# A change to a kernel

A Trainium2 kernel in Tile. Each change is traced through the code before it is run; then its result is given, and at the end why.

## The inputs

From the reference program:

~~~python
D_MODEL = 1024
BATCH = 1
SEQ = 256
DEPTH = 1
N_MIXERS = 4
NORM_EPS = 1e-6
GLA_HEADS = 4
GLA_DK = D_MODEL // 2
GLA_DV = D_MODEL
GLA_RANK = 16
GLA_TAU = 16.0
GLA_CHUNK = 64
GLA_IN = 2 * GLA_DK + 2 * GLA_DV + GLA_RANK
RWKV_HEAD = 64
RWKV_HEADS = D_MODEL // RWKV_HEAD
RWKV_DECAY_RANK = 64
RWKV_A_RANK = 64
RWKV_GATE_RANK = 128
RWKV_GN_EPS = 64e-5
RWKV_SHIFT_MIXES = 6
SB_HEADS = 16
SB_HEAD_DIM = D_MODEL // SB_HEADS
SB_BLOCK = 128
ML_HEADS = 4
ML_DK = D_MODEL // 2
ML_DV = D_MODEL
ML_CHUNK = 64
ML_IN = 2 * ML_DK + 2 * ML_DV + 2 * ML_HEADS
FFN_DIM = 2816
CONV_WIDTH = 3
ATT_HEADS = 8
ATT_HEAD_DIM = 128
KV_LATENT = 256
IDX_HEADS = 8
IDX_DIM = 64
TOPK_MAX = 256
Q_BLOCK = 128
ATT_SCALE = ATT_HEAD_DIM ** -0.5
INDEX_SCALE = (IDX_HEADS ** -0.5) * (IDX_DIM ** -0.5)
DN_HEADS = 8
DN_DK = 128
DN_DV = 128
CONV_WIDTH_2 = 4
CHUNK = 64
N_GROUPS = 4
EXPERTS_PER_GROUP = 8
N_EXPERTS = N_GROUPS * EXPERTS_PER_GROUP
EXPERT_TOPK = 2
EXPERT_FF = 512
MOE_BLOCK = 128
def setup_inputs(seed=0):
    out = dict(first_inputs(seed))
    for name, value in second_inputs(seed + 1).items():
        if name != "x":
            out[name + "_2"] = value
    return out
def setup_inputs(seed=0):
    import zlib
    import numpy as np
    out = dict(_drawn_inputs(seed))
    spreads = {}
    factors = {'l0_gla_out_norm': 2.958,
     'l0_norm2': 2.858,
     'l0_ffn_conv_b': 2.822,
     'b_ada_2': 3.515,
     'kv_norm_g_2': 7.494,
     'dn_norm_g_2': 31.643}
    for name, (base, spread) in spreads.items():
        noise = np.random.default_rng([zlib.crc32(name.encode()), seed]).standard_normal(out[name].shape)
        drawn = base * np.exp(spread * noise) if base else spread * noise
        out[name] = jnp.asarray(drawn.astype(out[name].dtype))
    for name, factor in factors.items():
        out[name] = (out[name] * factor).astype(out[name].dtype)
    return out
~~~

## The kernel

This version passes the check below. Parts that the changes do not touch are left out, as marked.

~~~python
import itertools
from contextlib import ExitStack
import numpy as np
import concourse.bass as bass
import concourse.tile as tile
from concourse import mybir
F32 = mybir.dt.float32
F32R = mybir.dt.float32r
I32 = mybir.dt.int32
AF = mybir.ActivationFunctionType
ALU = mybir.AluOpType
AX = mybir.AxisListType.X
PSUM = bass.MemoryType.PSUM
DRAM = bass.MemoryType.DRAM
T, D = 256, 1024
FF = 2816
NE = 32
CAP = 64
NRAW, NHI, NLO = 6, 4, 4
N_WO, N_UP, DN_ADA = 5, 4, range(18)
BIG = 1e30
ALPHA = float(2.0 ** 0.25)
ATT_SCALE = 128.0 ** -0.5
IDX_SCALE = (8.0 ** -0.5) * (64.0 ** -0.5)
C_COLS = {}
# ... lines 26 to 28 left out
    same = (s // 64) == (t // 64)
# ... lines 30 to 44 left out
    for tb in range(2):
# ... lines 46 to 56 left out
CONST = constants()
N_KEEP = C_COLS["u16"][0]
V_SIZES = [("gcw", 66), ("ucw", 66), ("gcb", 22), ("ucb", 22), ("cvw", 96), ("c", 8), ("bada", 48), ("fn", 8), ("lg", 8),
           ("lb", 8)]
V_COLS = {}
# ... lines 62 to 65 left out
V_N = _o
R_NAMES = ["norm1", "out_norm", "norm2", "ln_g1", "ln_b1"]
R_N = len(R_NAMES) * 1024
S_SIZES = [("kvg", 256), ("dng", 128), ("alog", 8), ("dtb", 8)]
S_COLS = {}
# ... lines 71 to 74 left out
S_N = _o
def build(tc, I, out, dbg=None):
    nc = tc.nc
    with ExitStack() as ctx:
        _build(ctx, tc, nc, I, out, dbg or {})
def _build(ctx, tc, nc, I, out, dbg):
    pe, act, dve, pool = nc.tensor, nc.scalar, nc.vector, nc.gpsimd
    keep = ctx.enter_context(tc.tile_pool(name="keep", bufs=1))
    wp = ctx.enter_context(tc.tile_pool(name="wp", bufs=3))
    resp = ctx.enter_context(tc.tile_pool(name="resp", bufs=2))
    xsp = ctx.enter_context(tc.tile_pool(name="xsp", bufs=1))
    smp = ctx.enter_context(tc.tile_pool(name="smp", bufs=4))
    pm = ctx.enter_context(tc.tile_pool(name="pm", bufs=4, space=PSUM))
    ps = ctx.enter_context(tc.tile_pool(name="ps", bufs=4, space=PSUM))
    dp = ctx.enter_context(tc.tile_pool(name="dp", bufs=1, space=DRAM))
    def tap(name, ap):
        if name in dbg:
            nc.sync.dma_start(out=dbg[name], in_=ap)
    def bank(pool_=None, name="bank"):
        p = ps if pool_ is None else pool_
        return p.tile([128, 512], F32, tag="b", name=name)
    xres = resp.tile([128, 2, 1024], F32, tag="res", name="xres")
    cst = keep.tile([128, N_KEEP], F32, name="cst")
    rstk = ExitStack()
    rp = rstk.enter_context(tc.tile_pool(name="early", bufs=1, side="right", reuse_waits="tile"))
    cst2 = rp.tile([128, CONST.shape[1] - N_KEEP], F32, name="cst2")
    junks = ExitStack()
    junkp = junks.enter_context(tc.tile_pool(name="junkp", bufs=2, side="right", reuse_waits="tile"))
    adas = ExitStack()
    adap = adas.enter_context(tc.tile_pool(name="ada", bufs=1))
    gla = ExitStack()
    gp = gla.enter_context(tc.tile_pool(reuse_waits="tile", name="gla", bufs=1))
    def g4(shape, name):
        return gp.tile([128] + list(shape), F32, tag="g4", name=name, bufs=8)
# ... lines 109 to 115 left out
    mhalf = keep.tile([128, 32], F32, name="mhalf")
    pool.memset(mhalf, -0.5)
    vec = rp.tile([128, V_N], F32, name="vec")
    svec = rp.tile([128, S_N], F32, name="svec")
    def C(n):
        o, s = C_COLS[n]
        return cst[:, o:o + s] if o < N_KEEP else cst2[:, o - N_KEEP:o - N_KEEP + s]
    def V(n):
        o, s = V_COLS[n]
        return vec[:, o:o + s]
    def SV(n):
        o, s = S_COLS[n]
        return svec[:, o:o + s]
    ident = C("ident")
    def row(n, pl, eng=None, **kw):
        r = pl.tile([128, 1024], F32, name="row_" + n, **kw)
        i = R_NAMES.index(n)
        (eng or pool).dma_start(out=r, in_=I["rows"][i * 1024:(i + 1) * 1024].partition_broadcast(128))
        return r
    lo_last, hi_last, raw_last = [None], [None], [None]
    pins = []
    def wload(src, kn, cn):
        raw = wp.tile([128, kn, cn], F32, tag="raw", name="raw", bufs=NRAW)
        raw_last[0] = nc.sync.dma_start(out=raw, in_=src).ins
        lo = wp.tile([128, kn, cn], F32R, tag="lo", name="wlo", bufs=NLO)
        hi = wp.tile([128, kn, cn], F32R, tag="hi", name="whi", bufs=NHI)
        with ExitStack() as st:
            if pins:
                for i in pins.pop(0):
                    st.enter_context(tc.issue_after(i))
            hi_last[0] = act.activation(out=hi, in_=raw, func=AF.Copy).ins
            lo_last[0] = dve.tensor_tensor(out=lo, in0=raw, in1=hi.bitcast(F32), op=ALU.subtract).ins
        return hi, lo
    def kslice(w, k0, kn, c0, cn):
        return w[k0 * 128:(k0 + kn) * 128, c0:c0 + cn].rearrange("(k p) n -> p k n", p=128)
    mm_last = [None]
    def mm3(o, ah, al, bh, bl, start, stop, **kw):
        pe.matmul(o, lhsT=ah, rhs=bh, start=start, stop=False, **kw)
        pe.matmul(o, lhsT=ah, rhs=bl, start=False, stop=False, **kw)
        mm_last[0] = pe.matmul(o, lhsT=al, rhs=bh, start=False, stop=stop, **kw).ins
# ... lines 156 to 169 left out
    def linA_(xs, w, K, c0, sink, head=1, tail=1, fine=1):
        xh, xl = xs
        KT = K // 128
        for ct in range(2):
            p = [bank(pm) for _ in range(2)]
            def part(tb, k0, kn, hi, lo, cs=slice(0, 512)):
                ts = slice(tb * 128, (tb + 1) * 128)
                for k in range(kn):
                    kk = k0 + k
                    mm3(p[tb][:, cs], xh[:, kk, ts], xl[:, kk, ts], hi[:, k, cs], lo[:, k, cs], kk == 0, kk == KT - 1, skip_group_check=fine > 1)
# ... lines 180 to 199 left out
    def turns(*gens):
        gens = list(gens)
        while gens:
            for g in list(gens):
                try:
                    next(g)
                    yield
                except StopIteration:
                    gens.remove(g)
    def run(*gens):
        for _ in turns(*gens):
            pass
    def linA(*a, **k):
        run(linA_(*a, **k))
    def linB(*a, **k):
        run(linB_(*a, **k))
    def xtile(slot, dt=F32, name="xt", shape=(8, 256)):
        return xsp.tile([128] + list(shape), dt, tag=f"x{slot}", name=name)
    def split_pair(h, l):
        return xtile(h, F32R, "xh"), xtile(l, F32R, "xl")
    def tsplit_block(src, tb, xs, scale=1.0, kqs=(0, 1)):
        xh, xl = xs
        for kq in kqs:
# ... lines 223 to 234 left out
    def rsqrt(ms, eps, n):
        a = smp.tile([128, n], F32, tag="rs_a", name="rs_a")
        r = smp.tile([128, n], F32, tag="rs_r", name="rs_r")
        dve.tensor_scalar(out=a, in0=ms, scalar1=eps, scalar2=None, op0=ALU.add)
        pool.tensor_tensor(out=r, in0=a, in1=mhalf[:, :n], op=ALU.pow)
        return r
    def junk():
        return junkp.tile([128, 516], F32, tag="junk", name="junk")
    def rms_stat(src, n, scale):
        if n <= 512:
            ms = smp.tile([128, 1], F32, tag="ms", name="ms")
            act.activation(out=junk()[:, :n], in_=src, func=AF.Square, scale=scale, accum_out=ms)
            return rsqrt(ms, 1e-6, 1)
        m2 = smp.tile([128, 2], F32, tag="ms2", name="ms2")
        for i in range(2):
            half_stat(m2, i, src[:, i * 512:(i + 1) * 512])
        return half_rms(m2)
    def half_stat(m2, i, src):
        act.activation(out=junk()[:, :512], in_=src, func=AF.Square, scale=1 / 32.0, accum_out=m2[:, i:i + 1])
    def half_rms(m2):
        a = smp.tile([128, 1], F32, tag="rs_a1", name="rs_a1")
        r = smp.tile([128, 1], F32, tag="rs_r1", name="rs_r1")
        dve.scalar_tensor_tensor(out=a, in0=m2[:, 0:1], scalar=1e-6, in1=m2[:, 1:2], op0=ALU.add, op1=ALU.add)
        pow_last[0] = pool.tensor_tensor(out=r, in0=a, in1=mhalf[:, :1], op=ALU.pow).ins
        return r
    xs1 = split_pair(0, 1)
    def norm_split(src, g, tmp, tb, xs, r):
        for c in range(2):
            cs = slice(c * 512, (c + 1) * 512)
            dve.scalar_tensor_tensor(out=tmp[:, cs], in0=src[:, cs], scalar=r, in1=g[c], op0=ALU.mult, op1=ALU.mult)
        return tsplit_block(tmp, tb, xs)
    n1h = n1[:, 0:512], n1[:, 512:1024]
    va = gp.tile([128, 2, 1024], F32, name="va")
    def sink_v(ct, tb, p):
        act.activation(out=va[:, tb, ct * 512:(ct + 1) * 512], in_=p, func=AF.Copy)
    gv = linA_(xs1, I["l0_gla_w_in"], 1024, 1024, sink_v, head=2)
    r1 = rms_stat(xres[:, 0], 1024, 1 / 32.0), rms_stat(xres[:, 1], 1024, 1 / 32.0)
    for tb in range(2):
# ... lines 273 to 279 left out
    condT = adap.tile([128, 8], F32, name="condT")
    ada_acc = {}
    modT = adap.tile([128, 6, 8], F32, name="modT")
    def ada(m, kk):
        raw = wp.tile([128, 1024], F32, tag="raw", name="raw_a", bufs=NRAW)
        nc.sync.dma_start(out=raw, in_=I["w_ada_2"][0][kk * 128:(kk + 1) * 128, m * 1024:(m + 1) * 1024])
        if kk == 0:
            ada_acc[m] = adap.tile([128, 1024], F32, tag="ada", name="ada_acc")
# ... lines 288 to 310 left out
    def adas_():
        while ada_todo:
            ada(*ada_todo.pop(0))
            yield
    ada_gen = adas_()
    def ada_with(g):
        for _ in g:
            next(ada_gen, None)
            yield
    rowscr = dp.tile([9, 1024], F32, name="rowscr")
    ro = adap.tile([128, 9, 8], F32, name="ro")
    gbt = keep.tile([128, 2, 8], F32, name="gbt")
    sh1_, sc1_, gt1_, sh2_, sc2_, gt2_ = (modT[:, m] for m in range(6))
    def rows_out(n0, n):
        p = bank()
        pe.transpose(p[0:n * 8, 0:128], ro[:, n0:n0 + n].rearrange("p n j -> p (n j)"), ident)
        oT = adap.tile([n * 8, 128], F32, name=f"oT{n0}")
        dve.tensor_copy(out=oT, in_=p[0:n * 8, 0:128])
        pool.dma_start(out=rowscr[n0:n0 + n].rearrange("n (j c) -> (n j) c", j=8), in_=oT)
    def rows_a():
        dve.scalar_tensor_tensor(out=ro[:, 0], in0=sc1_, scalar=1.0, in1=V("fn"), op0=ALU.add, op1=ALU.mult)
        dve.tensor_scalar(out=ro[:, 1], in0=V("fn"), scalar1=ALPHA, scalar2=None, op0=ALU.mult)
        dve.tensor_copy(out=ro[:, 2], in_=sh1_)
        rows_out(0, 3)
    def rows_b():
        dve.tensor_scalar(out=ro[:, 3], in0=gt1_, scalar1=1.0, scalar2=None, op0=ALU.add)
        dve.tensor_scalar(out=ro[:, 4], in0=gt2_, scalar1=1.0, scalar2=None, op0=ALU.add)
        dve.scalar_tensor_tensor(out=ro[:, 5], in0=sc2_, scalar=1.0, in1=V("lg"), op0=ALU.add, op1=ALU.mult)
        dve.scalar_tensor_tensor(out=ro[:, 6], in0=sc2_, scalar=1.0, in1=V("lb"), op0=ALU.add, op1=ALU.mult)
        dve.tensor_tensor(out=ro[:, 6], in0=ro[:, 6], in1=sh2_, op=ALU.add)
        dve.tensor_scalar(out=ro[:, 7], in0=V("lg"), scalar1=ALPHA, scalar2=None, op0=ALU.mult)
        dve.tensor_scalar(out=ro[:, 8], in0=V("lb"), scalar1=ALPHA, scalar2=None, op0=ALU.mult)
        dve.tensor_copy(out=gbt, in_=ro[:, 5:7])
        rows_out(3, 6)
    def spread(src, n, ct, p=None):
        more, p = p is not None, bank() if p is None else p
        for j in range(4):
            r = n * 8 + ct * 4 + j
            pe.matmul(p[:, j * 128:(j + 1) * 128], lhsT=ident[0:src.shape[0], r:r + 1].to_broadcast([src.shape[0], 128]), rhs=src,
                      start=not more or j == 0, stop=not more, skip_group_check=more)
        return p
    def spread_to(out, src, n):
        for ct in range(2):
            act.activation(out=out[:, ct * 512:(ct + 1) * 512], in_=spread(src, n, ct), func=AF.Copy)
        return out
    def scrow(src, name, pl, **kw):
        r = pl.tile([128, 1024], F32, name=name, **kw)
        pool.dma_start(out=r, in_=src.partition_broadcast(128))
        return r
    with gla:
        w = I["l0_gla_w_in"]
        wup = gp.tile([17, 512], F32, name="wup")
# ... lines 363 to 365 left out
        al = gp.tile([32, 256], F32, name="al")
# ... lines 367 to 369 left out
        def sink_q(ct, p):
            act.activation(out=qT[:, ct * 2:ct * 2 + 2], in_=p, func=AF.Copy, scale=128.0 ** -0.5)
        def sink_k(ct, p):
            hs = slice(ct * 2, ct * 2 + 2)
            act.activation(out=kT[:, hs], in_=p, func=AF.Copy)
            for t in (en, ed):
                dve.tensor_tensor(out=t[:, hs], in0=t[:, hs], in1=kT[:, hs], op=ALU.mult)
        def sink_r(ct, tb, p):
            s = slice(ct * 512, (ct + 1) * 512)
            g = gp.tile([128, 512], F32, tag="gr", name="gr", bufs=2)
            act.activation(out=g, in_=p, func=AF.Silu)
            dve.tensor_tensor(out=og[tb][:, s], in0=og[tb][:, s], in1=g, op=ALU.mult)
            if ct == 0:
                tsplit_block(og[tb], tb, xs2, kqs=(0,))
# ... lines 384 to 390 left out
        for tb in range(2):
# ... lines 392 to 395 left out
        for tb in range(2):
# ... lines 397 to 423 left out
        for _ in range(GR):
            next(gr)
        after = mm_last[0]
        scT = g4([2, 4, 128], "scT")
        ket = g4([2, 4, 128], "ket")
        for tb in range(2):
# ... lines 430 to 442 left out
        for _ in range(GR2):
            next(gr)
        after = mm_last[0]
        S = [None] * 4
        og = []
        for tb in range(2):
            og.append(g4([1024], "og"))
            for h in range(4):
# ... lines 451 to 454 left out
                for half in range(2):
# ... lines 456 to 460 left out
                    if n < 3:
                        sp = bank()[:, 0:256]
                        pe.matmul(sp, lhsT=ket[rs, tb, h], rhs=va[rs, tb, vs], start=True, stop=True)
                        sn = gp.tile([128, 256], F32, tag=f"S{h}", name=f"S{h}", bufs=2)
# ... lines 465 to 473 left out
        for tb in range(2):
            tsplit_block(og[tb], tb, xs2, kqs=(1,))
    x1 = resp.tile([128, 2, 1024], F32, tag="res", name="x1")
    def sink_res(xin, xout, m2, more=None):
        def f(ct, tb, p):
            s = slice(ct * 512, (ct + 1) * 512)
            dve.tensor_tensor(out=xout[:, tb, s], in0=p, in1=xin[:, tb, s], op=ALU.add)
            half_stat(m2[tb], ct, xout[:, tb, s])
            if more:
                more(tb, s)
        return f
    def ms2s():
        return [smp.tile([128, 2], F32, tag="ms2", name="ms2") for _ in range(2)]
    m2x1 = ms2s()
    scr = [[dp.tile([8 * 16512], F32, name=f"scr{i}{hg}") for hg in range(2)] for i in range(2)]
    xs3 = split_pair(0, 1)
    hst = ExitStack()
    hp_ = hst.enter_context(tc.tile_pool(reuse_waits="tile", name="hrow", bufs=1))
    with tc.tile_pool(reuse_waits="tile", name="ffn", bufs=2) as fp:
        n2 = row("norm2", fp, bufs=1)
        xn2 = [fp.tile([128, 1024], F32, tag="xn", name="xn2") for _ in range(2)]
        def gained(tb, s):
            if s.start == 0:
                dve.tensor_tensor(out=xn2[tb][:, s], in0=x1[:, tb, s], in1=n2[:, s], op=ALU.mult)
# ... lines 498 to 503 left out
        for tb in range(2):
# ... lines 505 to 515 left out
        hh = fp.tile([128, 22, 256], F32R, name="hh", bufs=1)
        hl = fp.tile([128, 22, 256], F32R, name="hl", bufs=1)
# ... lines 518 to 523 left out
        def conv(p, c, ch, cw, cb, o):
            wv = V(cw).rearrange("p (j c) -> p j c", j=3)
            act.activation(out=o, in_=p[:, c], func=AF.Identity, scale=wv[:, 2, ch:ch + 1], bias=V(cb)[:, ch:ch + 1])
            dve.scalar_tensor_tensor(out=o[:, 1:], in0=p[:, c, :255], scalar=wv[:, 1, ch:ch + 1], in1=o[:, 1:],
                                     op0=ALU.mult, op1=ALU.add)
            dve.scalar_tensor_tensor(out=o[:, 2:], in0=p[:, c, :254], scalar=wv[:, 0, ch:ch + 1], in1=o[:, 2:],
                                     op0=ALU.mult, op1=ALU.add)
        for i in range(11):
            gu = {}
            def sink(nm, cw, cb):
                def f(ct, p):
                    o = fp.tile([128, 2, 256], F32, tag=nm, name=nm)
                    for c in range(2):
                        conv(p, c, i * 2 + c, cw, cb, o[:, c])
                    gu[nm] = o
                return f
# ... lines 540 to 548 left out
        xp = resp.tile([128, 2, 1024], F32, tag="res", name="xp")
        h1 = [fp.tile([128, 1024], F32, tag="xn", name=f"h1{i}") for i in range(2)]
        m2xp = ms2s()
        def scaled(tb, s):
            dve.tensor_tensor(out=h1[tb][:, s], in0=xp[:, tb, s], in1=sc1[:, s], op=ALU.mult)
# ... lines 554 to 567 left out
        for tb in range(2):
# ... lines 569 to 576 left out
    def sink_z(ct, tb, p):
        zv = ytok[tb].rearrange("p (h t) -> p h t", h=8)[:, ct * 4:ct * 4 + 4]
        act.activation(out=zv, in_=h4(p), func=AF.Silu)
        pool.tensor_tensor(out=zv, in0=zv, in1=SV("dng")[:, None, :].to_broadcast([128, 4, 128]), op=ALU.mult)
    gz = linA_(xsh, w, 1024, 4952, sink_z, head=ZH)
    for _ in range(ZH):
        next(gz)
    x2 = xp
    with tc.issue_after(lo_last[0]):
        for tb in range(2):
# ... lines 587 to 591 left out
    dst = dstk.enter_context(tc.tile_pool(reuse_waits="tile", name="second", bufs=1))
    dnk = ExitStack()
    dnp = dnk.enter_context(tc.tile_pool(reuse_waits="tile", name="dn", bufs=1))
    sbc = ExitStack()
    sb = sbc.enter_context(tc.tile_pool(reuse_waits="tile", name="idx", bufs=1))
    def q4(shape=(128, 4, 256), name="q4", bufs=1):
        return sb.tile(list(shape), F32, tag=name, name=name, bufs=bufs)
    cqk = [dst.tile([128, 8, 256], F32, tag="cq", name="cqk0")]
    ytok = [dnp.tile([128, 1024], F32, name=f"ytok{i}") for i in range(2)]
    bc4 = lambda ap: ap[:, :, None].to_broadcast([128, 4, 128])
    mg = resp.tile([128, 2, 1024], F32, tag="res", name="mg")
    g1_ = dst.tile([128, 2, 1024], F32, name="g1_")
    def sink_g(t):
        def f(ct, tb, p):
            act.activation(out=t[:, tb, ct * 512:(ct + 1) * 512], in_=p, func=AF.Tanh, scale=0.5)
        return f
    def sink_b(t, fin):
        def f(ct, tb, p):
            g = t[:, tb, ct * 512:(ct + 1) * 512]
            dve.scalar_tensor_tensor(out=g, in0=g, scalar=1.0, in1=p, op0=ALU.add, op1=ALU.mult)
            if fin:
                dve.tensor_tensor(out=g, in0=g, in1=g1_[:, tb, ct * 512:(ct + 1) * 512], op=ALU.add)
        return f
    kidx = sb.tile([128, 256], F32, name="kidx")
    smT = sb.tile([128, 256], F32, name="smT")
    def sink_sm(ct, p):
        act.activation(out=kidx[0:64], in_=p[0:64, 0], func=AF.Copy)
        act.activation(out=smT[64:96], in_=p[64:96, 0], func=AF.Copy)
    linB(xsh, I["wsm"], 0, 128, sink_sm)
    pool.dma_start(out=kidx[64:128], in_=kidx[0:64])
    smt = sb.tile([128, 2, 24], F32, name="smt")
    p = bank()
    for tb in range(2):
# ... lines 625 to 631 left out
        for tb in range(2):
# ... lines 633 to 636 left out
    for tb in range(2):
        r = rms_stat(pv[:, tb], 256, 1 / 16.0)
        dve.scalar_tensor_tensor(out=kv[:, tb], in0=pv[:, tb], scalar=r, in1=SV("kvg"), op0=ALU.mult, op1=ALU.mult)
    kvh = dst.tile([128, 2, 256], F32R, name="kvh")
    kvl = dst.tile([128, 2, 256], F32R, name="kvl")
# ... lines 642 to 644 left out
        for tb in range(2):
# ... lines 646 to 650 left out
    wi = sb.tile([128, 2, 8], F32, name="wi")
    dve.tensor_scalar(out=wi, in0=smt[:, :, 0:8], scalar1=IDX_SCALE, scalar2=None, op0=ALU.mult)
    mb = []
    for tb in range(2):
        Sk = 128 * (tb + 1)
        acc = sb.tile([128, 256], F32, tag="iacc", name="iacc", bufs=2)
        for h in range(8):
# ... lines 658 to 660 left out
            rl = sb.tile([128, 256], F32, tag="rl", name="rl", bufs=3)
# ... lines 662 to 668 left out
        v0 = sb.tile([128, 256], F32, tag="tkv", name="tkv", bufs=2)
        v1 = sb.tile([128, 256], F32, tag="tkv", name="tkw", bufs=2)
# ... lines 671 to 674 left out
        for it in range(8):
            m8 = sb.tile([128, 8], F32, tag="m8", name="m8", bufs=2)
            dve.max(out=m8, in_=v0[:, :Sk])
            dve.match_replace(out=v0[:, :Sk], in_to_replace=m8, in_values=v0[:, :Sk], imm_value=-3e38)
        m = dst.tile([128, 256], F32, tag="mb", name="mb", bufs=2)
# ... lines 680 to 682 left out
    cqk.append(xtile(0, name="cqk1"))
    cvs = xtile(1, name="cvs")
    def dn_conv(hg, *others):
        cv = {"q": cqk[hg][:, 0:4], "k": cqk[hg][:, 4:8], "v": cvs[:, hg * 4:hg * 4 + 4]}
        ssq = smp.tile([128, 2, 2, 4], F32, tag="ssq", name="ssq", bufs=2)
        convs = []
        for i, (nm, base) in enumerate((("q", 0), ("k", 8), ("v", 16))):
# ... lines 690 to 714 left out
        def allc():
            for g in convs:
                yield from g
        return cv, ssq, turns(allc(), *others)
    def s16(name, n=8):
        return dst.tile([128, 2, n], F32, name=name)
    b8 = lambda ap: ap[:, None, :].to_broadcast([128, 2, 8])
    av, bv = smt[:, :, 8:16], smt[:, :, 16:24]
    za = sb.tile([128, 2, 8], F32, name="za")
    zb = sb.tile([128, 2, 8], F32, name="zb")
# ... lines 725 to 730 left out
    ea = sb.tile([128, 8], F32, name="ea")
# ... lines 732 to 734 left out
    be = s16("be")
# ... lines 736 to 738 left out
    GG = s16("GG", 16)
    p = bank()
    pv = p[:, 0:32].rearrange("p (t c) -> p t c", t=2)
    for tb in range(2):
# ... lines 743 to 745 left out
    G, GL = GG[:, :, 0:8], GG[:, :, 8:16]
# ... lines 747 to 751 left out
    wr = sb.tile([128, 8, 36], F32, name="wr")
    pool.dma_start(out=wr, in_=I["wr"].rearrange("(k p) n -> p k n", p=128))
    wgb = [keep.tile([128, 8, 36], F32, name="wg"), sb.tile([128, 8, 36], F32, name="wb")]
    wgs = sb.tile([128, 2, 36], F32, name="wgs")
    wst = keep.tile([128, 2, 36], F32, name="wst")
# ... lines 757 to 766 left out
    sb = sbc.enter_context(tc.tile_pool(reuse_waits="tile", name="dnb", bufs=1))
    def dtile(shape, name, bufs=1):
        return sb.tile([128] + list(shape), F32, tag=name, name=name, bufs=bufs)
    def turned(src):
        p = bank()
        for h in range(4):
            pe.transpose(h4(p)[:, h], src[:, h:h + 1].to_broadcast([128, 128]), ident)
        return p
    def dn_prep_a(hg, cv, ssq):
# ... lines 776 to 778 left out
        rqk = smp.tile([128, 2, 2, 4], F32, tag="rqk", name="rqk", bufs=2)
# ... lines 780 to 784 left out
        bk = smp.tile([128, 2, 4], F32, tag="bk", name="bk", bufs=2)
        kg = smp.tile([128, 2, 4], F32, tag="kg", name="kg", bufs=2)
        kt_ = smp.tile([128, 2, 4], F32, tag="kt", name="kt", bufs=2)
# ... lines 788 to 790 left out
        AT = dtile((2, 4, 128), "AT")
        qkT = dst.tile([128, 2, 4, 128], F32, tag="qkT", name="qkT", bufs=2)
        gl = smp.tile([128, 2, 4, 2], F32, tag="gl", name="gl", bufs=2)
        for tb in range(2):
# ... lines 795 to 824 left out
        W = dtile((512,), "am", 2)[0:64, 0:256].rearrange("p (a b) -> p a b", a=16)
# ... lines 826 to 834 left out
    def dn_prep_b(hg, d, others, n):
# ... lines 836 to 838 left out
        TT = dtile((2, 4, 128), "TT")
# ... lines 840 to 842 left out
        for tb in range(2):
# ... lines 844 to 853 left out
        for _ in itertools.islice(others, n):
            pass
        nwT = kbg
        for tb in range(2):
# ... lines 858 to 862 left out
        for l in (4, 5):
# ... lines 864 to 868 left out
            for tb in range(2):
                am = dtile((4, 128), "am", 2)
                pool.tensor_tensor(out=am, in0=AT[:, tb], in1=C(f"m{l}")[:, None, :].to_broadcast([128, 4, 128]), op=ALU.mult)
                X = dtile((4, 128), "X", 2)
# ... lines 873 to 878 left out
            for tb in range(2):
                X = Xs[tb]
# ... lines 881 to 889 left out
        for tb in range(2):
# ... lines 891 to 895 left out
    def dn_chunks(hg, d):
# ... lines 897 to 899 left out
        for n in range(4):
# ... lines 901 to 921 left out
            def inter(start):
                for h in range(4):
                    pe.matmul(pov[rs, h], lhsT=qd[:, h, n * 64:(n + 1) * 64], rhs=St[:, h], start=start and h == 0, stop=False, skip_group_check=True)
# ... lines 925 to 933 left out
            if half == 1:
# ... lines 935 to 938 left out
                ms = smp.tile([128, 4], F32, tag="ms4", name="ms4", bufs=2)
                dve.tensor_reduce(out=ms, in_=jv, op=ALU.add, axis=AX)
                dve.tensor_scalar(out=ms, in0=ms, scalar1=1 / 128.0, scalar2=1e-6, op0=ALU.mult, op1=ALU.add)
                rr = smp.tile([128, 4], F32, tag="rr4", name="rr4", bufs=2)
# ... lines 943 to 952 left out
    qa = dst.tile([128, 8, 256], F32, tag="cq", name="qa")
    def sink_qa(ct, p):
        act.activation(out=qa[:, ct * 2:ct * 2 + 2], in_=p, func=AF.Copy)
    kth, vat = [], []
    def kv_():
        wuk, wuv = (I[n][0].rearrange("h (k p) d -> p (h k) d", p=128) for n in ("w_uk_2", "w_uv_2"))
        for hp in range(4):
            if hp % 2 == 0:
                hi, lo = wload(wuk[:, hp * 4:hp * 4 + 8], 8, 128)
                kth.append(dst.tile([128, 4, 256], F32, tag="qkT", name="kth", bufs=2))
# ... lines 963 to 985 left out
    def more():
        yield from linA_(xsh, w, 1024, 7000, sink_g(g1_))
        yield from linB_(xsh, w, 0, 1024, sink_qa)
        yield from kv_()
# ... lines 990 to 994 left out
    for tb in range(2):
# ... lines 996 to 1001 left out
    pre = ctx.enter_context(tc.tile_pool(reuse_waits="tile", name="pre", bufs=1, side="right"))
    rowsT = pre.tile([48, 128], F32, name="rowsT")
    pool.dma_start(out=rowsT, in_=rowscr[3:9].rearrange("n (j c) -> (n j) c", j=8))
    sbc = ExitStack()
    sb = sbc.enter_context(tc.tile_pool(reuse_waits="tile", name="att", bufs=1))
# ... lines 1007 to 1009 left out
        for nm in ("w_gate_2", "w_up_2"):
# ... lines 1011 to 1048 left out
    def load(d, s):
        with tc.issue_after(piece_last[0]) if piece_last[0] else ExitStack():
            piece_last[0] = nc.sync.dma_start(out=d, in_=s).ins
    def wpiece(n=1):
        for _ in range(n):
# ... lines 1054 to 1059 left out
            if len(slot) == 2:
                parts = []
                for pl, tg, bf in slot:
                    pl = mp if pl == "pf" else pl
                    parts.append(pl.tile([128, 1024], F32, tag=tg, name="wmoe", bufs=bf))
            else:
                pl, tg, bf = slot
                pl = mp if pl == "pf" else pl
                t = pl.tile([128, 2048], F32, tag=tg, name="wmoe", bufs=bf)
# ... lines 1069 to 1081 left out
    yatt = xtile(1, F32R, "yatth"), sb.tile([128, 8, 256], F32R, name="yattl")
    def att_p(tb, hp):
# ... lines 1084 to 1093 left out
        mx = smp.tile([128, 2], F32, tag="mx", name="mx")
        dve.tensor_reduce(out=mx, in_=s, op=ALU.max, axis=AX)
        dve.tensor_scalar(out=mx, in0=mx, scalar1=-1.0, scalar2=None, op0=ALU.mult)
        sums = smp.tile([128, 2], F32, tag="sums", name="sums")
# ... lines 1098 to 1132 left out
    for _ in linA_(ydn, I["w_br_dn_2"][0], 1024, 0, sink_b(g1_, False)):
        if cnt[0] < NPE:
            wpiece()
    for i, _ in enumerate(linA_(yatt, I["w_br_att_2"][0], 1024, 0, sink_b(mg, True))):
# ... lines 1137 to 1142 left out
    mp = ctx2.enter_context(tc.tile_pool(reuse_waits="tile", name="moe", bufs=2))
    xsm = split_pair(1, 2)
    for tb in range(2):
        tsplit_block(mg[:, tb], tb, xsm, scale=0.5)
    gt1 = spread_to(mp.tile([128, 1024], F32, name="gt1", tag="xg", bufs=1), rowsT, 0)
    gbi = mp.tile([128, 2, 2, 4], F32, name="gbi", bufs=1)
    for n in range(2):
        pool.dma_start(out=gbi[:, n], in_=rowscr[5 + n].rearrange("(q p k) -> p q k", q=2, k=4))
    def mt(shape, name):
        return mp.tile([128] + list(shape), F32, name=name, bufs=1)
    lst = [smp.tile([128, 4, 6], F32, tag="bnst", name="bnst") for _ in range(2)]
    v3 = resp.tile([128, 2, 1024], F32, tag="res", name="v3")
    v3T = mp.tile([128, 8, 256], F32, tag="pf", name="v3T", bufs=NPF)
# ... lines 1156 to 1169 left out
        def more():
            p = bank()
            pv = p.rearrange("p (k t) -> p k t", k=4)
            for i, k in enumerate(ks):
                pe.transpose(pv[:, i], v3[:, tb, k * 128:(k + 1) * 128], ident)
            act.activation(out=v3T[:, ks[0]:ks[-1] + 1, tb * 128:(tb + 1) * 128], in_=pv[:, 0:len(ks)], func=AF.Copy)
            yield 1
            for k in ks:
                pe.matmul(plg[tb][:, 0:36], lhsT=v3T[:, k, tb * 128:(tb + 1) * 128], rhs=wgb[0][:, k], start=k == 0, stop=k == 7)
# ... lines 1179 to 1183 left out
        for _ in old:
            pass
    wpiece(N1 - cnt[0])
    def lstat(st):
        mvv = smp.tile([128, 2], F32, tag="bnmv", name="bnmv")
        dve.bn_aggr(out=mvv, in_=st)
        return mvv[:, 0:1], rsqrt(mvv[:, 1:2], 1e-5, 1)
    halves = [slice(0, 512), slice(512, 1024)]
    lg = mt([2, 36], "lg")
    mrs = []
# ... lines 1194 to 1198 left out
    sel_last = [None]
    n3h, n3l = (xtile(i, F32R, nm, (2, 2, 4, 128)) for i, nm in ((1, "n3h"), (2, "n3l")))
    pkq = lambda ap: ap.rearrange("p (c k) -> p k c", k=4)
    def route(tb):
        m, r = lstat(lst[tb])
        nm = smp.tile([128, 1], F32, tag="nm", name="nm")
        dve.scalar_tensor_tensor(out=nm, in0=m, scalar=-1.0, in1=r, op0=ALU.mult, op1=ALU.mult)
        l = lg[:, tb]
        dve.scalar_tensor_tensor(out=l, in0=wst[:, 0], scalar=nm, in1=wst[:, 1], op0=ALU.mult, op1=ALU.add)
        with ExitStack():
            dve.scalar_tensor_tensor(out=l, in0=plg[tb][:, 0:36], scalar=r, in1=l, op0=ALU.mult, op1=ALU.add)
        for q, cs in enumerate(halves):
            act.activation(out=n3[:, tb, cs], in_=v3[:, tb, cs], func=AF.Identity, scale=r, bias=nm)
            act.activation(out=n3h[:, tb, q], in_=pkq(n3[:, tb, cs]), func=AF.Copy)
        kg, e = kg_[:, tb], el[:, tb]
# ... lines 1214 to 1223 left out
        sel_last[0] = dve.tensor_scalar(out=sel[:, tb], in0=ke[:, tb], scalar1=k8[:, tb, 1:2], scalar2=None, op0=ALU.is_ge).ins
        for q, cs in enumerate(halves):
            dve.tensor_tensor(out=n3l[:, tb, q], in0=pkq(n3[:, tb, cs]), in1=n3h[:, tb, q].bitcast(F32), op=ALU.subtract)
        p = bank()
        if tb:
            pe.matmul(p[:, 0:32], lhsT=C("ones"), rhs=sel[:, 0], start=True, stop=False)
        i = pe.matmul(p[:, 0:32], lhsT=C("lall"), rhs=sel[:, tb], start=tb == 0, stop=True)
        dve.scalar_tensor_tensor(out=pos[:, tb], in0=sel[:, tb], scalar=-1000.0, in1=p[:, 0:32], op0=ALU.mult, op1=ALU.add)
        return i.ins
    def onehots(g, tb):
        return dve.tensor_tensor(out=dms[g][:, tb], in0=pos[:, tb, 4 * g:4 * g + 4, None].to_broadcast([128, 4, 64]),
                                 in1=C("io64")[:, None, :].to_broadcast([128, 4, 64]), op=ALU.is_equal).ins
    chain = [None]
    def inorder(f, *a, **k):
        with tc.issue_after(chain[0]) if chain[0] else ExitStack():
            i = f(*a, **k).ins
        if started:
            chain[0] = i
    started = []
    def pick(pv, g, ff, tb):
        q, k = ff // 4, ff % 4
        for i, n in enumerate((n3h, n3l)):
            inorder(pe.matmul, pv, lhsT=n[:, tb, q, k], rhs=dms[g][:, tb].rearrange("p e c -> p (e c)"),
                    start=tb == 0 and i == 0 and ff % 2 == 0, stop=tb == 1 and i == 1, skip_group_check=True)
    def pk(p, ff):
        return p[ff // 2][:, ff % 2 * 256:ff % 2 * 256 + 256]
    def dtile_():
        return mp.tile([128, 2, 4, 64], F32R, tag="dm", name="dm", bufs=1)
# ... lines 1252 to 1264 left out
    Gp = mp.tile([128, 2, 16, 4], F32R, name="Gp", bufs=1)
    def gates():
        eg = mt([2, 4], "eg")
        m1, m2 = m8[:, :, 0], m8[:, :, 1]
        dve.tensor_tensor(out=eg, in0=lg[:, :, 0:4], in1=bt(mg_, 4), op=ALU.subtract)
        act.activation(out=eg, in_=eg, func=AF.Exp)
        gp_ = mt([2], "gp")
        dve.tensor_reduce(out=gp_, in_=eg, op=ALU.add, axis=AX)
        p2 = mt([2], "p2")
        dve.tensor_tensor(out=p2, in0=m2, in1=m1, op=ALU.subtract)
        act.activation(out=p2, in_=p2, func=AF.Exp)
        ee = el
        dve.tensor_tensor(out=ee, in0=el, in1=bt(m1, 32), op=ALU.subtract)
        act.activation(out=ee, in_=ee, func=AF.Exp)
        dve.tensor_tensor(out=ee, in0=ee, in1=sel, op=ALU.mult)
# ... lines 1280 to 1283 left out
        for tb in range(2):
            v = Gm[:, tb].rearrange("p (r e) -> p r e", e=2)
            dve.tensor_copy(out=Gp[:, tb, :, 0:2], in_=v)
            dve.tensor_tensor(out=Gp[:, tb, :, 2:4], in0=v, in1=Gp[:, tb, :, 0:2].bitcast(F32), op=ALU.subtract)
        tap("Gm", Gm)
    def gather(g):
# ... lines 1290 to 1294 left out
        xg = mp.tile([128, 8, 256], F32, tag="xg", name="xg", bufs=1)
        for ff in range(8):
            if g and ff % 2 == 0:
                p = bank()
                pf_ = [p[:, 0:256], p[:, 256:512]]
                for i in range(2):
                    for tb in range(2):
                        pick(pf_[i], g, ff + i, tb)
            pv = pk(picked, ff) if g == 0 else pf_[ff % 2]
            g_, b_ = (gbi[:, n, ff // 4, ff % 4:ff % 4 + 1] for n in range(2))
            if ff % 2:
                dve.tensor_scalar(out=xg[:, ff], in0=pv, scalar1=g_, scalar2=b_, op0=ALU.mult, op1=ALU.add)
            else:
                act.activation(out=xg[:, ff], in_=pv, func=AF.Identity, scale=g_, bias=b_)
        if g == 0:
            with tc.issue_after(idm):
# ... lines 1311 to 1314 left out
        for q in range(2):
            for tb in range(2):
                d = dm[:, tb, 2 * q:2 * q + 2].bitcast(F32).rearrange("p e c -> p (e c)")
                inorder(pe.transpose, pv[:, q, tb], d, ident)
        for q in range(2):
            for tb in range(2):
                d = dm[:, tb, 2 * q:2 * q + 2].rearrange("p e c -> p (e c)")
                inorder(pe.matmul, pg[:, 4 * q:4 * q + 4], lhsT=d, rhs=Gp[:, tb, 2 * g + q], start=tb == 0 and q == 0, stop=tb == 1, skip_group_check=True)
        cT = mp.tile([128, 2, 2, 128], F32R, tag="cT", name="cT", bufs=2)
        act.activation(out=cT, in_=pv, func=AF.Copy)
        gs = mp.tile([128, 2], F32, tag="gs", name="gs", bufs=2)
# ... lines 1326 to 1329 left out
    NP = NE // 2
# ... lines 1331 to 1338 left out
    novi = mp.tile([1, 1], I32, name="novi", bufs=1)
    dve.tensor_copy(out=novi, in_=p[0:1, 0:1])
    dve.tensor_tensor(out=gov, in0=gov, in1=Gm, op=ALU.mult)
    normT = mp.tile([16, 128], F32, name="normT", bufs=1)
    pool.dma_start(out=normT, in_=I["rows"][3072:5120].rearrange("(q c) -> q c", q=16))
    def overflow():
        def wdyn(src):
            t = mp.tile([128, 512], F32, tag="dm", name="wdyn", bufs=1)
            pool.dma_start(out=t, in_=src)
            return t
        o = early("ov")
        started.clear()
        chain[0] = None
        a, hk, hT = o[:, 0:512], o[:, 512:640], h4(o[:, 512:1024])
        nover = nc.values_load(novi[0:1, 0:1], min_val=0, max_val=1024)
        with tc.If(nover > 0):
            with tc.For_i(0, NE, 1) as e:
                for tb in range(2):
                    for nm in ("w_gate_2", "w_up_2"):
                        gu = bank()
                        for f in range(8):
                            t = wdyn(I[nm][0, bass.ds(e, 1), f // 4 * 512:f // 4 * 512 + 512, :].rearrange("o (p k) n -> p (o k) n", k=4)[:, f % 4])
                            p = bank()
                            for i, n in enumerate((n3h, n3l)):
                                pe.matmul(p[:, 0:128], lhsT=n[:, tb, f // 4, f % 4].bitcast(F32), rhs=ident, start=i == 0, stop=i == 1)
                            act.activation(out=hk, in_=p[:, 0:128], func=AF.Identity, scale=gbi[:, 0, f // 4, f % 4:f % 4 + 1], bias=gbi[:, 1, f // 4, f % 4:f % 4 + 1])
                            pe.matmul(gu, lhsT=hk, rhs=t, start=f == 0, stop=f == 7)
                        if nm == "w_gate_2":
                            act.activation(out=a, in_=gu, func=AF.Silu)
                        else:
                            dve.tensor_tensor(out=a, in0=a, in1=gu, op=ALU.mult)
                    p = bank()
                    pv = p.rearrange("p (k t) -> p k t", k=4)
                    for k in range(4):
                        pe.transpose(pv[:, k], a[:, k * 128:(k + 1) * 128], ident)
                    act.activation(out=hT, in_=pv, func=AF.Copy)
                    py = [bank() for _ in range(2)]
                    for kk in range(4):
                        for ct, cs in enumerate(halves):
                            t = wdyn(I["w_down_2"][0, bass.ds(e, 1), kk * 128:(kk + 1) * 128, cs].rearrange("o p n -> p (o n)"))
                            pe.matmul(py[ct], lhsT=hT[:, kk], rhs=t, start=kk == 0, stop=kk == 3)
                    for ct, cs in enumerate(halves):
                        dve.scalar_tensor_tensor(out=a, in0=py[ct], scalar=gov[:, tb, bass.ds(e, 1)], in1=gt2[:, cs], op0=ALU.mult, op1=ALU.mult)
                        pe.matmul(yps[tb][ct], lhsT=ident, rhs=a, start=False, stop=False, skip_group_check=True)
            stats(0)
    fst = [smp.tile([128, 2, 6], F32, tag="bnst", name="bnst") for _ in range(2)]
    hst_ = []
    def early(name):
        return mp.tile([128, 1024], F32, tag="early", name=name, bufs=3)
    def four():
        return early("few").rearrange("p (a n) -> p a n", a=4)
    def gate_up(pr, xg):
        gps = {}
        off = pr % 2 * 128
        for nm in ("w_gate_2", "w_up_2"):
            p = bank()
            for k in range(8):
                for e in range(2):
                    inorder(pe.matmul, p[e * 64:e * 64 + 64], lhsT=xg[:, k, off + e * 64:off + e * 64 + 64], rhs=wt[pr, nm, e, k], start=k == 0, stop=k == 7)
            gps[nm] = p
            if nm == "w_gate_2":
                while late_:
                    late_.pop(0)()
# ... lines 1402 to 1407 left out
    def turn(hs_, last=False):
        p = bank()
        pv = p.rearrange("p (k t) -> p k t", k=4)
        for k in range(4):
            inorder(pe.transpose, pv[:, k], hs_[:, k // 2 * 256 + k % 2:k // 2 * 256 + 256:2], ident)
        hT = mp.tile([128, 4, 128], F32, tag="xg", name="hT", bufs=1) if last else h4(hst_[0][:, 1])
        act.activation(out=hT, in_=pv, func=AF.Copy)
        return hT
    late_ = []
    def down(pr, hT, cT, gs):
        q = pr % 2
        for c, cs in enumerate(halves):
            yp = bank()
            for k in range(4):
                for e in range(2):
                    es = slice(e * 64, e * 64 + 64)
                    inorder(pe.matmul, yp[es], lhsT=hT[:, k, es], rhs=wt[pr, "w_down_2", e, k][:, cs], start=k == 0, stop=k == 3)
            dve.scalar_tensor_tensor(out=yp, in0=yp, scalar=gs[:, q:q + 1], in1=gt2[:, cs], op0=ALU.mult, op1=ALU.mult)
            y2 = mp.tile([128, 2, 512], F32R, tag="early", name="y2", bufs=3)
            act.activation(out=y2[:, 0], in_=yp, func=AF.Copy)
            dve.tensor_tensor(out=y2[:, 1], in0=yp, in1=y2[:, 0].bitcast(F32), op=ALU.subtract)
            def combine(c=c, y2=y2):
                for tb in range(2):
                    for i in range(2):
                        inorder(pe.matmul, yps[tb][c], lhsT=cT[:, q, tb], rhs=y2[:, i], start=False, stop=False, skip_group_check=True)
            late_.append(combine)
            if c == 1:
                late_.pop(0)()
    def stats(c):
        for tb in range(2):
            dve.bn_stats(out=fst[tb][:, c], in_=yps[tb][c])
    def spare(shape, dt, name):
        return pre.tile([128] + shape, dt, tag="pe", name=name, bufs=NPE)
    def down_end(pr, hT, cT, gs, pl, hTl, cTl, gsl):
        q = pr % 2
        yp = [bank() for _ in range(2)]
        for k in range(4):
            for e in range(2):
                es = slice(e * 64, e * 64 + 64)
                for c, cs in enumerate(halves):
                    inorder(pe.matmul, yp[c][es], lhsT=hT[:, k, es], rhs=wt[pr, "w_down_2", e, k][:, cs], start=k == 0, stop=k == 3)
        ys = []
        for c, cs in enumerate(halves):
            dve.scalar_tensor_tensor(out=yp[c], in0=yp[c], scalar=gs[:, q:q + 1], in1=gt2[:, cs], op0=ALU.mult, op1=ALU.mult)
            ys.append(spare([2, 512], F32R, "y2e"))
            act.activation(out=ys[c][:, 0], in_=yp[c], func=AF.Copy)
            dve.tensor_tensor(out=ys[c][:, 1], in0=yp[c], in1=ys[c][:, 0].bitcast(F32), op=ALU.subtract)
        few = spare([4, 256], F32, "few")
        ql = pl % 2
        for c in range(2):
            yl = bank()
            for k in range(4):
                for e in range(2):
                    es = slice(e * 64, e * 64 + 64)
                    inorder(pe.matmul, yl[es], lhsT=hTl[:, k, es], rhs=wt[pl, "w_down_2", e, k, c], start=k == 0, stop=k == 3)
                if c == 0 and k == 1:
                    for cc in range(2):
                        for tb in range(2):
                            for i in range(2):
                                inorder(pe.matmul, yps[tb][cc], lhsT=cT[:, q, tb], rhs=ys[cc][:, i], start=False, stop=False, skip_group_check=True)
            for d in range(2):
                s = slice(d * 256, d * 256 + 256)
                ye = few[:, 2 * c + d]
                dve.scalar_tensor_tensor(out=ye, in0=yl[:, s], scalar=gsl[:, ql:ql + 1], in1=gt2[:, c * 512 + d * 256:c * 512 + d * 256 + 256], op0=ALU.mult, op1=ALU.mult)
                for tb in range(2):
                    yq = yps[tb][c][:, s]
                    inorder(pe.matmul, yq, lhsT=cTl[:, ql, tb].bitcast(F32), rhs=ye, start=False, stop=True, skip_group_check=True)
            if c == 0:
                stats(c)
    todo = None
    started.append(1)
    for pr in range(NP):
# ... lines 1480 to 1482 left out
        if last:
            lgb = [spread_to(wp.tile([128, 1024], F32, tag="raw", name="lgb", bufs=NRAW), normT, n) for n in range(2)]
# ... lines 1485 to 1487 left out
        if pr == 1:
            yps = [[bank(pm) for _ in range(2)] for _ in range(2)]
            for ct in range(2):
                for tb in range(2):
                    spread(rowsT, 5, ct, yps[tb][ct])
            gt2 = spread_to(early("gt2"), rowsT, 1)
        if pr == RES:
            for ct in range(2):
                pa = spread(rowsT, 4, ct)
                few = four()
                for tb in range(2):
                    for q in range(0, 512, 256):
                        ax = few[:, tb * 2 + q // 256]
                        dve.tensor_tensor(out=ax, in0=n3[:, tb, ct * 512 + q:ct * 512 + q + 256], in1=pa[:, q:q + 256], op=ALU.mult)
                        inorder(pe.matmul, yps[tb][ct][:, q:q + 256], lhsT=ident, rhs=ax, start=False, stop=False, skip_group_check=True)
        if last:
            down_end(*todo, pr, turn(hs_, True), *back)
            overflow()
            stats(1)
# ... lines 1507 to 1510 left out
    mrs = [lstat(fst[tb]) for tb in range(2)]
    fin = xtile(2, name="fin", shape=(2, 1024))
    nm1 = smp.tile([128, 1], F32, tag="nm", name="nm1")
    dve.scalar_tensor_tensor(out=nm1, in0=mrs[1][0], scalar=-1.0, in1=mrs[1][1], op0=ALU.mult, op1=ALU.mult)
    for c, cs in enumerate(halves):
        act.activation(out=fin[:, 1, cs], in_=yps[1][c], func=AF.Identity, scale=mrs[1][1], bias=nm1)
    for tb, c in ((1, 0), (0, 0), (0, 1), (1, 1)):
        v, cs = fin[:, tb, halves[c]], halves[c]
        if tb == 0:
            dve.scalar_tensor_tensor(out=v, in0=yps[tb][c], scalar=mrs[tb][0], in1=lgb[0][:, cs], op0=ALU.subtract, op1=ALU.mult)
            dve.scalar_tensor_tensor(out=v, in0=v, scalar=mrs[tb][1], in1=lgb[1][:, cs], op0=ALU.mult, op1=ALU.add)
        else:
            eng = (pool, dve)[c]
            eng.tensor_tensor(out=v, in0=v, in1=lgb[0][:, cs], op=ALU.mult)
            eng.tensor_tensor(out=v, in0=v, in1=lgb[1][:, cs], op=ALU.add)
        nc.sync.dma_start(out=out[0, tb * 128:(tb + 1) * 128, cs], in_=v)
NPE, NPF, N1 = 6, 3, 19
GR, GR2 = 0, 3
RES = 4
FIRST, EP = 11, 2
RA, RB = 5, 2
TA, TB = 1, 2
BA, AHD = (0, 2), 3
# ... lines 1534 to 1536 left out
    def fm(a, n):
        return a.reshape(-1, n, 128).transpose(2, 0, 1).reshape(128, -1)
# ... lines 1539 to 1557 left out
DIRECT = ["x", "l0_gla_w_in", "l0_gla_w_out", "l0_ffn_w_up", "l0_ffn_w_down", "w_ada_2", "w_in_2", "w_uk_2",
          "w_uv_2", "w_br_att_2", "w_br_dn_2", "w_out_2", "w_gate_2", "w_up_2", "w_down_2"]
def kernel(**inputs):
    import concourse.bacc as _bacc
    from concourse.bass_utils import run_bass_kernel_spmd as _run
    nc = _bacc.Bacc("TRN2", target_bir_lowering=False, num_devices=1, dynamic_dma_scratch_size=4096)
    arrays, I = {}, {}
    for n, a in pack(inputs).items():
        arrays[f"in_{n}_dram"] = a
        I[n] = nc.dram_tensor(f"in_{n}_dram", a.shape, mybir.dt.from_np(a.dtype), kind="ExternalInput").ap()
    out = nc.dram_tensor("out_0_dram", (1, T, D), F32, kind="ExternalOutput").ap()
# ... lines 1569 to 1573 left out
~~~

## The check

Each version is built for the chip and then run in the instruction-level simulator with its race detector on. The run must end, and the outputs must be finite and agree with the reference within bounds. A version can fail by a data race, a semaphore race, a deadlock, NaN or inf, wrong values, a read of memory that it has not written, or a refusal by the build. The simulator fills memory that was never written with NaN and refuses most reads of bytes that still belong to an earlier tile. Tile gives a tile its slot at its first write; tiles of one tag take their slots in the order in which the code first writes them, while other ready work may be reordered; a deadlock over slots is found when the kernel is built. The race detector takes semaphore waits and drains, with what follows from them, as order. Queue order serves between TensorE's matmuls and transposes, except in the row-tile case below; on another engine it does not order a compute instruction's write after an earlier compute instruction's read, whatever the distance. It also counts as data races, when nothing orders them, two engines on one PSUM bank and 32-partition quadrant, reads included; two matmuls from different row tiles of one tiling mode into one bank and quadrant; and two Pool instructions in which different Q7 cores both read or both write the same 16 partitions, the cores being counted from each operand's start partition. A wait on an engine's compute instruction covers its earlier compute instructions. Most reads of SBUF or PSUM bytes last written under another tensor's name are refused, padding included.

## Change 1, to the kernel above

~~~diff
--- before.py
+++ after.py
@@ -1380,7 +1380,7 @@
                     for ct, cs in enumerate(halves):
                         dve.scalar_tensor_tensor(out=a, in0=py[ct], scalar=gov[:, tb, bass.ds(e, 1)], in1=gt2[:, cs], op0=ALU.mult, op1=ALU.mult)
                         pe.matmul(yps[tb][ct], lhsT=ident, rhs=a, start=False, stop=False, skip_group_check=True)
-            stats(0)
+            ending()
     fst = [smp.tile([128, 2, 6], F32, tag="bnst", name="bnst") for _ in range(2)]
     hst_ = []
     def early(name):
@@ -1436,6 +1436,24 @@
     def stats(c):
         for tb in range(2):
             dve.bn_stats(out=fst[tb][:, c], in_=yps[tb][c])
+    def ending():
+        for c in range(2):
+            stats(c)
+        mrs = [lstat(fst[tb]) for tb in range(2)]
+        nm1 = smp.tile([128, 1], F32, tag="nm", name="nm1")
+        dve.scalar_tensor_tensor(out=nm1, in0=mrs[1][0], scalar=-1.0, in1=mrs[1][1], op0=ALU.mult, op1=ALU.mult)
+        for c, cs in enumerate(halves):
+            act.activation(out=fin[:, 1, cs], in_=yps[1][c], func=AF.Identity, scale=mrs[1][1], bias=nm1)
+        for tb, c in ((1, 0), (0, 0), (0, 1), (1, 1)):
+            v, cs = fin[:, tb, halves[c]], halves[c]
+            if tb == 0:
+                dve.scalar_tensor_tensor(out=v, in0=yps[tb][c], scalar=mrs[tb][0], in1=lgb[0][:, cs], op0=ALU.subtract, op1=ALU.mult)
+                dve.scalar_tensor_tensor(out=v, in0=v, scalar=mrs[tb][1], in1=lgb[1][:, cs], op0=ALU.mult, op1=ALU.add)
+            else:
+                eng = (pool, dve)[c]
+                eng.tensor_tensor(out=v, in0=v, in1=lgb[0][:, cs], op=ALU.mult)
+                eng.tensor_tensor(out=v, in0=v, in1=lgb[1][:, cs], op=ALU.add)
+            nc.sync.dma_start(out=out[0, tb * 128:(tb + 1) * 128, cs], in_=v)
     def spare(shape, dt, name):
         return pre.tile([128] + shape, dt, tag="pe", name=name, bufs=NPE)
     def down_end(pr, hT, cT, gs, pl, hTl, cTl, gsl):
@@ -1454,8 +1472,8 @@
             dve.tensor_tensor(out=ys[c][:, 1], in0=yp[c], in1=ys[c][:, 0].bitcast(F32), op=ALU.subtract)
         few = spare([4, 256], F32, "few")
         ql = pl % 2
-        for c in range(2):
-            yl = bank()
+        yls = [bank() for _ in range(2)]
+        for c, yl in enumerate(yls):
             for k in range(4):
                 for e in range(2):
                     es = slice(e * 64, e * 64 + 64)
@@ -1467,13 +1485,11 @@
                                 inorder(pe.matmul, yps[tb][cc], lhsT=cT[:, q, tb], rhs=ys[cc][:, i], start=False, stop=False, skip_group_check=True)
             for d in range(2):
                 s = slice(d * 256, d * 256 + 256)
-                ye = few[:, 2 * c + d]
-                dve.scalar_tensor_tensor(out=ye, in0=yl[:, s], scalar=gsl[:, ql:ql + 1], in1=gt2[:, c * 512 + d * 256:c * 512 + d * 256 + 256], op0=ALU.mult, op1=ALU.mult)
-                for tb in range(2):
-                    yq = yps[tb][c][:, s]
-                    inorder(pe.matmul, yq, lhsT=cTl[:, ql, tb].bitcast(F32), rhs=ye, start=False, stop=True, skip_group_check=True)
-            if c == 0:
-                stats(c)
+                dve.scalar_tensor_tensor(out=few[:, 2 * c + d], in0=yl[:, s], scalar=gsl[:, ql:ql + 1], in1=gt2[:, c * 512 + d * 256:c * 512 + d * 256 + 256], op0=ALU.mult, op1=ALU.mult)
+        for c in range(2):
+            for tb in range(2):
+                for d in range(2):
+                    inorder(pe.matmul, yps[tb][c][:, d * 256:d * 256 + 256], lhsT=cTl[:, ql, tb].bitcast(F32), rhs=few[:, 2 * c + d], start=False, stop=True, skip_group_check=True)
     todo = None
     started.append(1)
     for pr in range(NP):
@@ -1502,28 +1518,13 @@
                         inorder(pe.matmul, yps[tb][ct][:, q:q + 256], lhsT=ident, rhs=ax, start=False, stop=False, skip_group_check=True)
         if last:
             down_end(*todo, pr, turn(hs_, True), *back)
+            fin = spare([2, 1024], F32, "fin")
+            ending()
             overflow()
-            stats(1)
             break
         if todo is not None:
             down(*todo)
         todo = pr, turn(hs_), *back
-    mrs = [lstat(fst[tb]) for tb in range(2)]
-    fin = xtile(2, name="fin", shape=(2, 1024))
-    nm1 = smp.tile([128, 1], F32, tag="nm", name="nm1")
-    dve.scalar_tensor_tensor(out=nm1, in0=mrs[1][0], scalar=-1.0, in1=mrs[1][1], op0=ALU.mult, op1=ALU.mult)
-    for c, cs in enumerate(halves):
-        act.activation(out=fin[:, 1, cs], in_=yps[1][c], func=AF.Identity, scale=mrs[1][1], bias=nm1)
-    for tb, c in ((1, 0), (0, 0), (0, 1), (1, 1)):
-        v, cs = fin[:, tb, halves[c]], halves[c]
-        if tb == 0:
-            dve.scalar_tensor_tensor(out=v, in0=yps[tb][c], scalar=mrs[tb][0], in1=lgb[0][:, cs], op0=ALU.subtract, op1=ALU.mult)
-            dve.scalar_tensor_tensor(out=v, in0=v, scalar=mrs[tb][1], in1=lgb[1][:, cs], op0=ALU.mult, op1=ALU.add)
-        else:
-            eng = (pool, dve)[c]
-            eng.tensor_tensor(out=v, in0=v, in1=lgb[0][:, cs], op=ALU.mult)
-            eng.tensor_tensor(out=v, in0=v, in1=lgb[1][:, cs], op=ALU.add)
-        nc.sync.dma_start(out=out[0, tb * 128:(tb + 1) * 128, cs], in_=v)
 NPE, NPF, N1 = 6, 3, 19
 GR, GR2 = 0, 3
 RES = 4
~~~

### Trace

1. The hunks in order.
- Hunk 1: inside `tc.If(nover > 0)`, `stats(0)` becomes `ending()`. It touches `fst`, `yps`, `fin`, `lgb`, `out` and tags `bnmv`, `rs_a`, `rs_r`, `nm`.
- Hunk 2: new `ending()`: `stats(0)`, `stats(1)`, two `lstat`, `nm1`, the normalisation into `fin`, four stores to `out`.
- Hunks 3 and 4: `down_end` creates both `yl` banks up front (pool `ps`, tag `b`, bufs 4). The final combine matmuls move into their own loop. The early `stats(0)` goes.
- Hunk 5: `fin` moves from `xtile(2)` to `spare([2, 1024], F32)` (pool `pre`, tag `pe`, bufs `NPE` = 6). `ending()` runs before `overflow()`. The tail after the loop is removed.

2. The combine values. `few[:, 2*c+d]` for (c,d) = (0,0), (0,1), (1,0), (1,1) gives columns 0, 1, 2, 3, all written before the new loop. Each matmul adds into `yps[tb][c][:, d*256:d*256+256]` with `start=False`, so the bits set by `spread(rowsT, 5, ct, ...)` stay set. The eight matmuls are the same as before, and only their order differs. The Trainium skill, PSUM — Partial Sum Buffer, states that `last_mm` has no observable effect, so the four `stop=True` per token block change nothing.

3. Bank slots in `down_end`. `yp[0]` and `yp[1]` take two of the four `b` slots and `yls` take two more. Slots are given at first write: `yls[0]` at c=0, k=0 and `yls[1]` at c=1, k=0, the same points as before. Each `yl` is released by its two `scalar_tensor_tensor` reads, which depend on no later PE work. No cycle arises in `ps`.

4. Closure of `fin`. `ending` is defined before `fin` is assigned, but both live in `_build`. The assignment `fin = spare(...)` runs before the first call. `lgb` is assigned under `if last` earlier in the same trip, so both names resolve.

5. Size of tag `pe`. `fin` is 2 × 1024 × 4 = 8192 bytes per partition. `ys` and `few` are 4096 each. Does the tag grow to six slots of 8192 from six of 4096? `wpiece` prints a branch that makes `[128, 2048]` F32 tiles of 8192 bytes under a tag `tg`, and it runs while `cnt[0] < NPE`. The table that names `tg` is left out. The printed lines suggest 8192-byte slots already, and the total cannot be formed.

6. Slots of tag `pe` at the end. The printed allocations are `ys[0]`, `ys[1]`, `few`, `fin`, which is four of six. `ys` and `few` are released by the combines, which come before any write of `fin`. Weight pieces under this tag are read by matmuls that precede `stats`. `fin` is held to the end of the `If`, and nothing inside `overflow` allocates from `pre`. It cannot block anyone.

7. Who writes `fin` before it is read? For tb=1 the ACT `activation` fills `fin[:, 1, cs]` for both halves before the Pool or DVE in-place ops. For tb=0 the first `scalar_tensor_tensor` writes `v` from `yps[0][c]`. Each store reads a written range, under the one name `fin`. The old `fin` shared `x2` with `n3l`, which `overflow` still reads. The move to `pe` avoids waiting on that tile, which would have closed a cycle.

8. Small tags in `smp`, bufs 4.
- `bnmv`: `route` takes 2, the first `ending` takes 2, the second takes 2. The fifth and sixth need releases of older tiles, all of whose readers come before the `If`.
- `rs_a`, `rs_r`: the same count. `r` from `route` is last read in `route` on the printed lines.
- `nm`: 2 + 1 + 1 = 4, within the bufs.
- `fst`: created once outside the `If`, rewritten inside. The old code did this for column 0; both columns are written before each `bn_aggr` by `for c in range(2): stats(c)`.

New `smp` tiles are now first written inside the `If` body, outside the `For_i`. All waits for their slots point backwards to work before the block.

9. Path with `nover` = 0. The `If` is skipped. The first `ending()` has read `yps` after the last combine, with statistics over both halves, and stored all four quarters: (1,0), (0,0), (0,1), (1,1). This equals the old tail. The value of `nover` for these inputs depends on left-out lines; 512 picks over 32 experts average 16 against `CAP` = 64.

10. Path with `nover` > 0. The loop accumulates onto `yps` after the first `ending` has read it. The same PSUM page allows a synchronised read in the middle of a group, and the reads leave the bits alone. The PE write after the ACT and DVE reads is a write-after-read on the tile, which Tile tracks. The second `ending` recomputes everything from `yps` and not from the old `fin`, so the values are final.

11. The two sets of stores to `out`. Are they ordered? The Trainium skill, DMA: Bandwidth & Descriptors, says one queue does not order two DMAs. The order comes from `fin` instead. The second write of `v` must wait for the completion of the first store that reads `v`, and the second store reads that new `v`. For (1,0): store A, then `act.activation(out=fin[:, 1, cs])`, then the Pool ops, then store B, each on a semaphore.

12. PSUM sharing. `yps[1][c]` is read by DVE `bn_stats`, then by ACT, which needs `nm1` and so follows both stats. `yps[0][c]` is read by DVE only. PE in the loop follows by step 10. Each `yps` tile has its own bank in `pm`.

13. Operand legality and neighbours. Pool touches `fin` and `lgb` in SBUF only, with all operands from partition 0. Its two in-place ops on `v` are a read after write that Tile orders. Each DVE op has one PSUM tensor input. New inside the `If` are the Pool `pow`, ACT with pointer scalars, and sync-queue stores. The stores feed no later instruction, so their completion rests on the tail drain. The Trainium skill does not say how that is closed.

14. Removed tail. The waits that go with it are the slot wait of `x2` on `n3l` and the reads of `yps` after the `If`. Nothing after the `If` remains that needs them. `mrs` at line 1193 is a separate variable from the local in `ending`.

15. Weighing. No fault is certain on the printed lines. Two risks remain: a build refusal if `pe` slots were 4096 bytes (step 5), and the stores issued inside the conditional block (step 13). The riskiest new access is the second store to `out`, closed by the rewrite of `fin` waiting on the first store. The version is expected to pass.

Verdict before the run: it passes the check (chance of passing: 69 in 100).

### Result

The version passed the check. It also gave the right result on a Trainium2 chip.

## Why change 1 passed

A near version deadlocked:

~~~text
DeadlockException: Deadlock detected!
Tile fin_9653 (needed by I-9749, InstTensorScalarPtr from kernel.py::1450) is waiting for a slot of tag 'x2' of pool 'xsp' (bufs=1); all of that tag's slots are held by n3l_7361.
If the tiles on a line above must be live at the same time, raise bufs= for their tag or give some of them another tag.
  line 1570, in kernel: with tile.TileContext(nc) as tc:
~~~

From that version to this one:

~~~diff
--- before.py
+++ after.py
@@ -1518,6 +1518,6 @@
                         inorder(pe.matmul, yps[tb][ct][:, q:q + 256], lhsT=ident, rhs=ax, start=False, stop=False, skip_group_check=True)
         if last:
-            fin = xtile(2, name="fin", shape=(2, 1024))
             down_end(*todo, pr, turn(hs_, True), *back)
+            fin = spare([2, 1024], F32, "fin")
             ending()
             overflow()
~~~

The weakest place was the slot of `fin`. The change calls `ending()` before `overflow()`, so `fin` is first written while `n3l` still has readers to come: the matmuls under `for i, n in enumerate((n3h, n3l))` inside the `If`. `n3l` comes from `xtile(2, ...)`, tag `x2` of pool `xsp`, `bufs=1`.

The near version kept `fin = xtile(2, name="fin", shape=(2, 1024))`. The message names the pair: `fin_9653`, needed by `I-9749`, waits for tag `x2`, held by `n3l_7361`. `n3l` is released only after the `If`, and the `If` follows the first `ending()`, because it adds into `yps` and rewrites `fin` after that call has read them. The build found the cycle, so no program existed.

The rule comes from the message: tiles live at the same time need more `bufs` or another tag. `fin = spare([2, 1024], F32, "fin")` supplies the other tag, `pe` with `NPE` = 6. Its printed tiles in `down_end` (`ys[0]`, `ys[1]`, `few`) are last read before `stats`, and `overflow` calls no `spare`. In the original kernel the same `xtile(2, ...)` line was safe because the tail stood after `overflow()`.

The repeated stores to `out` are ordered through `fin`: its rewrite waits on the first store. No message shows whether that branch executed.

The trace in hindsight. Step 7 decided it: the move to `pe` avoids the wait on `n3l`, the cycle that the near version's message names. Step 6 supplied the count, four printed tiles in six slots. Three details are false, and none bears on the result. Step 8 gives `rs_a` and `rs_r` the same count as `bnmv`, but `rms_stat(pv[:, tb], 256, 1 / 16.0)` also calls `rsqrt` twice, so the printed lines give at least eight tiles of each tag, not six. Step 13 lists ACT with pointer scalars as new inside the `If`, but `act.activation(out=hk, ...)` already took `scale` and `bias` from `gbi` there. Step 13 also gives each DVE op one PSUM tensor input; the true count is at most one, since the op that writes `nm1` and the second op on `v` have none.

Steps 5, 6, 8 and 9 rested partly on left-out lines: the slot table of `wpiece`, the rest of `route`, and the value of `nover`. The result settles step 5's doubt about space, since the kernel built, and shows that the builder accepts stores inside the `If`. It does not show that `nover > 0` occurred, so steps 10 and 11 stand on the code alone; that path is likely not run.

To carry over. When a tail is moved ahead of a block such as `overflow()`, take each tile that the tail first writes, find the present holder of its tag, and check whether that holder is still read in the block that now comes later. With `bufs=1` such a read closes a cycle if the block must follow the tail, as here because it adds into what the tail has read, and the tile then needs more `bufs` or a tag whose holders finish earlier.
